# A change to a kernel

A Trainium2 kernel in raw Bass. Each change is traced through the code before it is run; then its result is given, and at the end why.

## The inputs

From the reference program:

~~~python
D_MODEL = 1024
BATCH = 1
SEQ = 256
DEPTH = 1
HEAD_DIM = 64
NSA_HEADS = 8
NSA_KV_GROUPS = 2
NSA_HPG = NSA_HEADS // NSA_KV_GROUPS
NSA_WIDTH = NSA_HEADS * HEAD_DIM
NSA_KV_WIDTH = NSA_KV_GROUPS * HEAD_DIM
CMP_LEN = 32
CMP_STRIDE = 16
CMP_HIDDEN = 2 * HEAD_DIM
SLC_BLOCK = 64
SLC_TOPN = 16
WINDOW = 512
MOBA_HEADS = 8
MOBA_WIDTH = MOBA_HEADS * HEAD_DIM
MOBA_BLOCK = 256
MOBA_TOPK = 3
TOTAL_HEADS = NSA_HEADS + MOBA_HEADS
Q_CHUNK = 32
RMS_EPS = 1e-6
COL_WIDTHS = (NSA_WIDTH, 6 * NSA_KV_WIDTH, 3 * NSA_HEADS, NSA_WIDTH, 3 * MOBA_WIDTH, MOBA_WIDTH, 2 * D_MODEL)
IN_COLS = NSA_WIDTH + 6 * NSA_KV_WIDTH + 3 * NSA_HEADS + NSA_WIDTH + 3 * MOBA_WIDTH + MOBA_WIDTH + 2 * D_MODEL
GRID_W = 64
CTX_LEN = 256
H_A = 8
KV_A = 2
G_A = H_A // KV_A
DH_A = 64
WINDOW_2 = 128
BLOCK = 128
BAND = BLOCK + 2 * WINDOW_2
H_B = 8
NOPE_B = 64
ROPE_B = 32
V_B = 64
Q_RANK = 384
KV_RANK = 256
MLA_SCALE = (NOPE_B + ROPE_B) ** -0.5
W_QA = H_A * DH_A
W_KA = KV_A * DH_A
def setup_inputs(seed=0):
    out = dict(first_inputs(seed))
    for name, value in second_inputs(seed + 1).items():
        if name != "x":
            out[name + "_2"] = value
    return out
def setup_inputs(seed=0):
    import zlib
    import numpy as np
    out = dict(_drawn_inputs(seed))
    spreads = {}
    factors = {'cmp_pe_k': 8.0,
     'ctx_2': 4.127,
     'b_mod_2': 8.0,
     'norm_attn_2': 8.0,
     'norm_ffn_2': 8.0,
     'sink_2': 8.0,
     'q_norm_2': 8.0,
     'kv_norm_2': 8.0,
     'w_q_up_2': 4.202}
    for name, (base, spread) in spreads.items():
        noise = np.random.default_rng([zlib.crc32(name.encode()), seed]).standard_normal(out[name].shape)
        drawn = base * np.exp(spread * noise) if base else spread * noise
        out[name] = __import__('jax').numpy.asarray(drawn.astype(out[name].dtype))
    for name, factor in factors.items():
        out[name] = (out[name] * factor).astype(out[name].dtype)
    return out
~~~

## The kernel

This version passes the check below. Parts that the changes do not touch are left out, as marked.

~~~python
from contextlib import ExitStack
import numpy as np
import concourse.bass as bass
from concourse import mybir
F32 = mybir.dt.float32
F32R = mybir.dt.float32r
ALU = mybir.AluOpType
ACT = mybir.ActivationFunctionType
AX_X = mybir.AxisListType.X
P = 128
S = 256
TOK = S // P
D = 1024
KC = D // P
HD = 64
EPS = 1e-6
FAR = 1e30
# ... lines 18 to 21 left out
CMPW = 16
# ... lines 23 to 30 left out
E = 16
CAP = 32
# ... lines 33 to 35 left out
STREAM = (["W0", "W1", "W2", "W3", "W4", "M0", "WC", "W5", "M1", "W6", "M2", "W7", "M3", "W8", "M4", "W9", "M5",
           "WA", "M6", "W10", "M7", "W11", "M8", "WB", "M9", "C0", "M10", "WO0", "M11", "WO1", "C1", "KU0",
           "X2", "X1", "X0", "QU", "KU1", "OUT0", "OUT1"]
          + [f"{m}{g}.{i}" for g in range(NG) for m in ("G", "U", "D") for i in range(4)])
# ... lines 40 to 42 left out
LATE = {"KU0": 0, "X2": 1, "X1": 0, "X0": 1, "QU": 0, "KU1": 1, "OUT0": 2, "OUT1": 3}
# ... lines 44 to 46 left out
        return EXPERT_CYCLE[(n - N_DENSE) % len(EXPERT_CYCLE)]
    return n % 2 if n < SECOND else LATE.get(STREAM[n], (1, 4, 0)[(n - SECOND) % 3])
BUFFER = [buffer_of(n) for n in range(len(STREAM))]
# ... lines 50 to 56 stand in the diff
         "wa01", "wa11", "gB00", "gB10", "cxT00", "cxT01", "cxT10", "cxT11", "gB01", "gB11",
         "wb00", "wb10", "ck0", "ck1", "wb01", "wb11", "mT00", "mT10", "mT01", "mT11", "modT1",
         "wo00", "cc0", "cc1", "wo10", "clT", "wo01", "wo11", "ckv00", "ckv01", "ckv10", "ckv11", "hT00", "hT01",
         "bG0", "bG1", "modT2", "bF0", "bF1", "hT10", "hT11", "kc0", "kc1", "kc2", "kc3",
# ... lines 61 to 70 left out
LAST_USE = {"W0": "qa1", "W1": "kvs", "W2": "va1", "W3": "qb1", "W4": "kb1", "W5": "vb1", "W6": "za1", "W7": "zb1",
            "W8": "gA10", "W9": "gA11", "W10": "gB10", "W11": "gB11", "WA": "wa11", "WB": "wb11", "WC": "cH",
            "C0": "ck1", "C1": "cc1", "KU0": "ckv11", "WO0": "wo10", "WO1": "wo11", "X2": "xa12", "X1": "xa11",
            "X0": "xa10", "QU": "qu11", "KU1": "xkv11", "OUT0": "ou10", "OUT1": "ou11"}
NSA, WIN, MOBA = range(3)
# ... lines 76 to 78 left out
def schedule():
    out = []
    for name in DENSE:
        for k in range(1, len(SPLIT)):
            if LAST_USE[SPLIT[k - 1]] == name and SPLIT[k] not in SPLIT_AFTER.values():
# ... lines 84 to 87 left out
        if name in SPLIT_AFTER:
            k = SPLIT.index(SPLIT_AFTER[name])
            out.append(("split", (k, sum(i == ("split", (k, q)) for i in out for q in range(4)))))
        if name in MOD_AFTER:
            out.append(("mod", MOD_AFTER[name]))
# ... lines 93 to 110 left out
def build(nc, A, out):
    ctx = ExitStack()
    with ctx:
        def sem(name):
            return ctx.enter_context(nc.semaphore(name))
# ... lines 116 to 130 left out
        tabs = sb("tabs", 4096)
# ... lines 132 to 135 left out
        vc = vvc[:, 1536:6656]
# ... lines 137 to 140 left out
        modr = sb("modr", 1536)
        rope = lat[:, 1792:2176]
        small = sb("small", 1400)
        used = {}
        def view(tensor, start, cols, pattern=None, **sizes):
            v = tensor[:, start:start + cols]
            return v.rearrange(pattern, **sizes) if pattern else v
        def tiny(cols):
            a = used.get("small", 0)
            used["small"] = a + cols
            assert a + cols <= 1400
            return small[:, a:a + cols]
# ... lines 153 to 202 left out
        kvT = view(vc, 0, 512, "p (i s) -> p i s", i=2)
        kv2 = view(vc, 512, 1024, "p (i g s) -> p i g s", i=2, g=2)
        blk = view(vc, 1536, 960, "p (i l n) -> p i l n", i=2, l=LP)
        cE = view(vc, 2496, 256)
        cH = view(vc, 2752, 256)
        hkT = view(vc, 3008, 30)
        hvR = view(vc, 3072, 256, "p (g h n) -> p g h n", g=2, h=4)
        w2k = view(vc, 3328, 128)
        w2v = view(vc, 3456, 64)
        kcD = view(vc, 3520, 32, "p (g n) -> p g n", g=2)
        vcD = view(vc, 3552, 512, "p (g d) -> p g d", g=2)
        cB = view(vc, 4064, 256)
        cM = view(vc, 4320, 256)
        cS = view(vc, 4576, 256)
        cP = view(vc, 512, 512, "p (i h n) -> p i h n", i=4, h=4)
        cPT = view(vc, 1024, 512, "p (i q) -> p i q", i=4)
        pe = view(vc, 4832, 32, "p (i l) -> p i l", i=2)
        spn = sp[:, :].rearrange("p (u b k) -> p u b k", u=2, b=2)
        ptn = pt[:, :].rearrange("p (u b k) -> p u b k", u=2, b=2)
        post = view(vc, 2048, 1024)
        hcT = zz[:, :].rearrange("p (c s) -> p c s", c=KC)
        hfull = hcT
        cn = view(vc, 0, 2048, "p (t d) -> p t d", t=TOK)
# ... lines 226 to 231 left out
        gG = view(vc, 3072, 1024)
        gF = view(vc, 4096, 1024)
        vm = view(vc, 0, 2048, "p (t h d) -> p t h d", t=2 * TOK, h=HB)
# ... lines 235 to 240 left out
        kmT = tabs[:, :].rearrange("p (h s) -> p h s", h=HB)
        wB = view(modr, 0, 1024, "p (t k) -> p t k", t=TOK)
        oT = zz[:, :].rearrange("p (c s) -> p c s", c=KC)
# ... lines 244 to 249 stand in the diff
        oh = view(modr, 0, 1024, "p (t s) -> p t s", t=TOK)
        ohv = view(pt, 0, 1024, "p (t s) -> p t s", t=TOK)
        ohT = view(qk, 4096, 1024, "p (g s) -> p g s", g=NG)
        hE = view(sp, 0, 512)
        hA = view(sp, 512, 512)
        hT = view(sp, 1024, 512)
        yE = view(pt, 0, 1024)
# ... lines 257 to 263 stand in the diff
        kvn = tiny(2)
        sink = tiny(8)
        iota = tiny(CAP)
        wr = tiny(KC * E).rearrange("p (c e) -> p c e", c=KC)
        cc = tiny(2 * KC)
        ccE = tiny(2 * KC)
        csil = tiny(KC * 32).rearrange("p (c v) -> p c v", c=KC)
        gates = tiny(48).rearrange("p (t i) -> p t i", t=TOK)
        ss = tiny(16)
        rs = tiny(16)
        half = tiny(4)
        mx = tiny(8).rearrange("p (u i) -> p u i", u=2)
        nm = tiny(8).rearrange("p (u i) -> p u i", u=2)
        sums = tiny(48).rearrange("p (u i) -> p u i", u=12)
        rc = tiny(48).rearrange("p (u i) -> p u i", u=12)
        cst = tiny(48).rearrange("p (i n) -> p i n", i=3)
        mx2 = tiny(32)
        nm2 = tiny(32)
        sm2 = tiny(32)
        sk2 = tiny(32)
        rc2 = tiny(32)
        scl = tiny(4 * KC).rearrange("p (i c) -> p i c", i=4)
        aff = tiny(32).rearrange("p (t e) -> p t e", t=TOK)
        slt = tiny(32).rearrange("p (t e) -> p t e", t=TOK)
        rst = tiny(8)
        affT = view(pt, 1024, 256)
        work = view(pt, 1280, 256)
        top8 = tiny(8)
# ... lines 292 to 294 left out
        bank = [ctx.enter_context(nc.psum_tensor(f"bank{i}", [P, 512], F32)) for i in range(8)]
        DB = bank[0:2]
        MB = bank[2]
# ... lines 298 to 300 left out
        OB = (VB, MB)
# ... lines 302 to 309 left out
        const_in = sem("const_in")
        nsa_table_in = sem("nsa_table_in")
        moba_table_in = [sem(f"moba_table_in{i}") for i in range(2)]
# ... lines 313 to 320 stand in the diff
        zeroed = sem("zeroed")
        picked = sem("picked")
        kp_zeroed = sem("kp_zeroed")
# ... lines 324 to 335 left out
        mod_kept = sem("mod_kept")
# ... lines 337 to 389 left out
        def D_(name):
            return DB[BANK_OF[name]]
        def filled(eng, name):
            eng.wait_ge(d_ready[BANK_OF[name]], USE_OF[name])
        def kept(eng, name):
            eng.wait_ge(d_free[BANK_OF[name]], USE_OF[name])
# ... lines 396 to 423 left out
        def leave(ins, name):
            ins.then_inc(d_free[BANK_OF[name]], 1)
        def bc(t, n):
            return t.rearrange("p (k n) -> p k n", n=1).to_broadcast([P, t.shape[1], n])
        def over(t, n):
            return t.rearrange("p (n k) -> p n k", n=1).to_broadcast([P, n, t.shape[1]])
# ... lines 430 to 440 left out
        def unit_turned(eng, u, copy):
            eng.wait_ge(u_turn, u + 1)
            if u >= 8:
                eng.wait_ge(u_pv, u // 4 - 1)
# ... lines 445 to 450 stand in the diff
            stream = A["stream"]
            for t in range(TOK):
                eng.dma_start(xn[:, t, :], A["x"][t * P:(t + 1) * P, :]).then_inc(x_in[t], 16)
            for n, name in enumerate(STREAM):
# ... lines 455 to 476 left out
                if name == STREAM[-1]:
                    both = [t_.rearrange("p (e h n) -> p e h n", e=EG, h=2) for t_ in (slot(name), stream[n, :, :])]
                    for h in range(2):
# ... lines 480 to 491 stand in the diff
            eng.wait_ge(out_done, 16 * TOK)
        @block.scalar
        def _(eng):
            act = nc.scalar
            steps = [0]
            def own(ins):
                steps[0] += 1
                ins.then_inc(act_step, 1)
                eng.wait_ge(act_step, steps[0])
            eng.dma_start(ident[:, :], A["ident"]).then_inc(early_in, 16)
            eng.dma_start(gcol, A["norm_pre"]).then_inc(early_in, 16)
            def copy(dst, src, name=None, scale=1.0):
                ins = act.activation(dst, src, ACT.Copy, scale=scale)
                if name:
                    leave(ins, name)
                return ins
# ... lines 508 to 510 left out
                    eng.wait_ge(squares, n_sq[0])
                act.activation(junk, src, ACT.Square, accum_out=ss[:, k:k + 1]).then_inc(squares, 1)
                n_sq[0] += 1
# ... lines 514 to 523 stand in the diff
                eng.dma_start(sink, A["sink"].to_broadcast([P, 8])).then_inc(const_in, 16)
            def turned_mod(name, dst, add, mult):
                filled(eng, name)
                t = int(name[-2])
                for c in range(4):
                    k = 4 + c
                    ins = act.activation(dst[:, k, t * P:(t + 1) * P], D_(name)[:, c * P:(c + 1) * P], ACT.Identity,
                                         bias=add[:, k:k + 1], scale=mult[:, k:k + 1])
                leave(ins, name)
            for kind, n in SCHEDULE:
                if kind == "split":
# ... lines 535 to 540 left out
                    copy(quarter(weight_parts, name, q), quarter(slot(name), name, q)).then_inc(split_a, 1)
                elif kind == "score":
                    u = n
                    eng.wait_ge(maxed, u + 1)
                    for b in range(2):
                        for q in range(TOK):
                            k = spn[:, u % 2, b, P * q:P + S * q]
                            ins = act.activation(k, k, ACT.Exp, bias=nm[:, u % 2, 2 * b + q:2 * b + q + 1],
                                                 accum_out=sums[:, u, 2 * b + q:2 * b + q + 1])
                    ins.then_inc(exps, 1)
                elif kind == "turn":
# ... lines 552 to 555 left out
                    copy(ptn[:, u % 2, 0, :], TB[0][:, 0:CAUSAL]).then_inc(turned_a, 1)
                elif kind == "dense":
# ... lines 558 to 567 left out
                    elif name in ("qa0", "qa1", "qb0", "qb1"):
# ... lines 569 to 572 left out
                        dst = qaT if name[1] == "a" else qbT
                        copy(dst[:, 2 * i:2 * i + 2, :], D_(name)[:, :].rearrange("p (j s) -> p j s", j=2), name, HD ** -0.5)
# ... lines 575 to 577 left out
                    elif name in ("va0", "va1"):
# ... lines 579 to 582 left out
                        if t == 1:
                            eng.wait_ge(const_in, 16 * (len(constants) + 1))
                            act.activation(ccE, cc, ACT.Tanh, scale=0.5).then_inc(cond_tanh, 1)
# ... lines 586 to 591 left out
                    elif name in ("za0", "za1", "zb0", "zb1"):
                        filled(eng, name)
                        dst = za if name[1] == "a" else zb
                        act.activation(dst[:, int(name[2]), :], D_(name)[:, :], ACT.Tanh, scale=0.5)\
                           .then_inc(tanhs, 1)
                    elif name[:2] in ("gA", "gB"):
# ... lines 598 to 601 left out
                        leave(act.activation(eg[:, t, 512 * h:512 * h + 512], D_(name)[:, :], ACT.Tanh, scale=0.5), name)
# ... lines 603 to 608 left out
                    elif name == "cP":
                        filled(eng, name)
                        copy(cPT, D_(name)[:, :].rearrange("p (i q) -> p i q", i=4), name)
                    elif name[:3] in ("yaT", "ybT"):
                        filled(eng, name)
                        t = int(name[3])
                        copy((yaT if name[1] == "a" else ybT)[:, :, t * P:(t + 1) * P], D_(name)[:, :].rearrange("p (c s) -> p c s", c=4), None, 0.5)\
                            .then_inc(high_ready, 1)
                    elif name[:2] == "mT":
                        filled(eng, name)
                        t, h = int(name[2]), int(name[3])
                        copy(uhigh[:, 4 * h:4 * h + 4, t * P:(t + 1) * P],
                             D_(name)[:, :].rearrange("p (c s) -> p c s", c=4), None, 0.5).then_inc(high_ready, 1)
                    elif name in ("cxT01", "cxT11"):
                        turned_mod(name, hcT, mc[:, 1, 0:8], scl[:, 1, :])
                    elif name in ("hT01", "hT11"):
                        turned_mod(name, hfull, mc[:, 0, 0:8], scl[:, 0, :])
                        kept(eng, name)
                        t = int(name[2])
                        copy(uhigh[:, 4:8, t * P:(t + 1) * P], hfull[:, 4:8, t * P:(t + 1) * P]).then_inc(high_ready, 1)
                    elif name in ("ck0", "ck1"):
                        filled(eng, name)
                        copy(pc[:, int(name[2]), 0:256], D_(name)[:, 0:256], name)
                    elif name in ("cc0", "cc1"):
                        filled(eng, name)
                        t = int(name[2])
                        copy(pc[:, t, 256:544], D_(name)[:, 0:288], name)
                        kept(eng, name)
                        sum_squares(pc[:, t, 256:512], 6 + t, pt[:, 0:256])
                    elif name[:2] == "wo":
                        filled(eng, name)
                        t, h = int(name[2]), int(name[3])
                        copy(rn[:, t, 512 * h:512 * h + 512], D_(name)[:, :], name)
                        if h == 1:
                            kept(eng, f"wo{t}0")
                            kept(eng, name)
                            sum_squares(rn[:, t, :], 4 + t, sp[:, 0:D])
# ... lines 646 to 656 stand in the diff
                        w = 512 if h < 2 else 416
                        copy(px[:, t, 512 * h:512 * h + w], D_(name)[:, 0:w], name)
                        if h == 1:
# ... lines 660 to 663 left out
                    elif name in ("qwT0", "qwT1"):
                        filled(eng, name)
                        t = int(name[3])
                        copy(qwT[:, :, t * P:(t + 1) * P], D_(name)[:, :].rearrange("p (j s) -> p j s", j=4), name,
                             HD ** -0.5)
                    elif name[:2] == "qu":
# ... lines 670 to 672 left out
                        copy(qcat[:, t, :, :].rearrange("p h d -> p (h d)")[:, 480 * h:480 * h + w], D_(name)[:, 0:w], name)
                    elif name[:3] in ("ckv", "xkv"):
# ... lines 675 to 678 left out
                        copy(kcat[:, tk, 4 * h:4 * h + 4, 0:NOPE], src[:, :, 0:64])
                        leave(copy(vm[:, tk, 4 * h:4 * h + 4, :], src[:, :, 64:128]), name)
                        if name == "ckv11":
                            eng.wait_ge(x1_ready, 2)
                            sum_squares(xn[:, 1, :], 9, sp[:, 0:D])
                    elif name[:2] in ("qm", "kx", "kc") and int(name[2]) % 2 == 0:
                        filled(eng, name)
                        copy(mla_turned(name), D_(name)[0:QK, :].rearrange("p (h s) -> p h s", h=2), name)
            def soften(u):
                eng.wait_ge(u_neg, u + 1)
                if u < 16:
                    act.activation(sp3[:, u % 3, :], sp3[:, u % 3, :], ACT.Exp, bias=nm2[:, u:u + 1],
                                   accum_out=sm2[:, u:u + 1]).then_inc(u_exp, 1)
                    h = (u // 2) % 2 * 4 + u // 4
                    act.activation(sk2[:, u:u + 1], sink[:, h:h + 1], ACT.Exp, bias=nm2[:, u:u + 1]).then_inc(u_sink, 1)
                else:
                    eng.wait_ge(u_turn, u - 2)
                    act.activation(sp3[:, u % 3, :], SB[u % 2][:, :], ACT.Exp, bias=nm2[:, u:u + 1], scale=MLA_SCALE,
                                   accum_out=sm2[:, u:u + 1]).then_inc(u_exp, 1)
            for r in range(36):
                if r < 32:
                    soften(r)
                if 2 <= r < 34 and not vector_turns(r - 2):
                    unit_turned(eng, r - 2, copy).then_inc(u_turned_a, 1)
                if r % 4 == 2 and r >= 10 or r == 35:
                    p = 7 if r == 35 else (r - 10) // 4
                    eng.wait_ge(u_pv, p + 1)
                    copy(oT[:, p, :], OB[p % 2][:, 0:S]).then_inc(u_out, 1)
            def chosen(src, g):
                for c in range(4):
                    ins = act.activation(xs[:, g % 2, c, :], src[:, c * P:(c + 1) * P], ACT.Identity,
                                         bias=mc[:, 0, 24 + c:25 + c], scale=scl[:, 2, c:c + 1])
                return ins
            for name in TAIL:
# ... lines 713 to 716 left out
                elif name in ("rT01", "rT11"):
                    turned_mod(name, uT, mc[:, 0, 24:32], scl[:, 2, :])
                    if name == "rT11":
                        eng.dma_start(nfin, A["norm_final"].to_broadcast([P, D])).then_inc(fin_in, 16)
# ... lines 721 to 726 left out
            for g in range(NG):
# ... lines 728 to 731 left out
                if g == 0:
                    eng.wait_ge(side_turn, 1)
                    copy(ohT[:, 0:2, :], bank[2][:, :].rearrange("p (g s) -> p g s", g=2)).then_inc(side_a, 1)
# ... lines 735 to 738 left out
                copy(hT, bank[0][:, :], scale=0.5).then_inc(e_hT, 1)
# ... lines 740 to 742 left out
                copy(yE[:, 0:512], bank[2][:, :]).then_inc(e_y, 1)
# ... lines 744 to 747 left out
        def _(eng):
# ... lines 749 to 754 left out
            pool.memset(view(vc, 3520, 544), 0.0).then_inc(zeroed, 1)
            eng.wait_ge(zeroed, 1)
            for n, (k, w) in enumerate([(0, 1), (1, 1), (2, 2), (6, 2), (4, 1), (8, 1), (5, 1), (9, 1), (10, 2), (12, 2),
# ... lines 758 to 761 left out
                if n == 1:
                    eng.wait_ge(blocks_ready, 2)
                    pool.memset(view(vc, 512, 512), 0.0).then_inc(zeroed, 1)
# ... lines 765 to 777 left out
        def _(eng):
# ... lines 779 to 823 left out
            def dense(name):
# ... lines 825 to 912 left out
                elif name[:4] == "modT":
                    r = int(name[4])
                    eng.wait_ge(mod_kept, r + 1)
# ... lines 916 to 1017 left out
            def mod_slot(n):
# ... lines 1019 to 1021 left out
                if n % 4 == 0 and n:
                    eng.wait_ge(mod_kept, n // 4)
# ... lines 1024 to 1272 left out
        def _(eng):
# ... lines 1274 to 1277 left out
            def own(ins):
                steps[0] += 1
                ins.then_inc(dve_step, 1)
                eng.wait_ge(dve_step, steps[0])
            def mean_root(k, w, width, n_squares):
                eng.wait_ge(squares, n_squares)
                dve.tensor_scalar(ss[:, k:k + w], ss[:, k:k + w], 1.0 / width, EPS, ALU.mult, ALU.add).then_inc(means, 1)
# ... lines 1285 to 1297 left out
            def normalise(t, k, n_squares, dst=rn):
                mean_root(k + t, 1, D, n_squares)
                dve.tensor_scalar(dst[:, t, :], xn[:, t, :], rs[:, k + t:k + t + 1], None, ALU.mult).then_inc(normed, 1)
            def block1_norm(t):
# ... lines 1302 to 1304 left out
                dve.tensor_tensor(xn[:, t, :], xn[:, t, :], rn[:, t, :], ALU.add).then_inc(x1_ready, 1)
# ... lines 1306 to 1350 left out
            def unit_mask(u):
# ... lines 1352 to 1359 left out
                for b in range(2):
                    h = j + 4 * b if kind != MOBA else 2 * j + b
                    for q in range(TOK):
                        w = P if q == 0 else S
                        src = SB[1 - q][:, b * w:(b + 1) * w]
                        ins = dve.tensor_tensor_reduce(spn[:, u % 2, b, P * q:P * q + w], src,
                                                       table[:, h, P * q:P * q + w], 1.0, -3e38, ALU.add, ALU.max,
# ... lines 1367 to 1370 left out
            def unit_out(u):
                kind, j = UNITS[u]
                eng.wait_ge(pvs, u + 1)
                own(dve.reciprocal(rc[:, u, :], sums[:, u, :]))
                if kind != MOBA:
                    i = 8 * (kind + 1) + j
                    own(dve.tensor_tensor(rc[:, u, :].rearrange("p (b q) -> p b q", b=2),
                                          rc[:, u, :].rearrange("p (b q) -> p b q", b=2),
                                          gates[:, :, i:i + 5:4].rearrange("p q b -> p b q"), ALU.mult))
                for b in range(2):
                    h = j + 4 * b if kind != MOBA else 2 * j + b
                    for q in range(TOK):
                        o = VB[:, 128 * b + 64 * q:128 * b + 64 * q + 64]
                        r = rc[:, u, 2 * b + q:2 * b + q + 1]
                        dst = (ob if kind == MOBA else oa)[:, q, HD * h:HD * h + HD]
                        if kind == WIN:
                            ins = dve.scalar_tensor_tensor(dst, o, r, dst, ALU.mult, ALU.add)
                        else:
                            ins = dve.tensor_scalar(dst, o, r, None, ALU.mult)
                ins.then_inc(outs, 1)
            n_high = [0]
            def low_part(name, dst, high):
                n_high[0] += 1
                eng.wait_ge(high_ready, n_high[0])
                leave(dve.scalar_tensor_tensor(dst, D_(name)[:, :].rearrange("p (c s) -> p c s", c=4), 0.5, high.bitcast(F32),
                                               ALU.mult, ALU.subtract), name)
            for kind, n in SCHEDULE:
# ... lines 1398 to 1410 left out
                    dve.tensor_copy(ptn[:, u % 2, 1, :], TB[1][:, 0:CAUSAL]).then_inc(turned_b, 1)
                elif kind == "pv":
                    unit_out(n)
# ... lines 1414 to 1420 stand in the diff
                    dve.tensor_tensor(mo[:, 2048:3072], mo[:, 2048:3072], zz[:, 0:1024], ALU.mult).then_inc(ya_ready, 1)
                elif kind == "yb":
                    eng.wait_ge(outs, 12)
                    dve.tensor_tensor(mo[:, 3072:4096], mo[:, 3072:4096], zz[:, 1024:2048], ALU.mult).then_inc(yb_ready, 1)
                elif kind == "context":
                    eng.wait_ge(ctx_in, 16)
                    for t in range(TOK):
                        own(dve.tensor_tensor_reduce(pt[:, 0:D], cn[:, t, :], cn[:, t, :], 1.0, 0.0, ALU.mult,
                                                     ALU.add, ss[:, 2 + t:3 + t]))
                    mean_root(2, 2, D, 2)
# ... lines 1431 to 1433 left out
                elif kind == "dense":
                    name = n
                    if name[:2] == "xT":
# ... lines 1437 to 1440 left out
                        if h == 0:
                            own(dve.tensor_tensor(uhigh[:, 0:4, t * P:(t + 1) * P],
# ... lines 1443 to 1453 left out
                        leave(ins, name)
                    elif name == "kvc":
                        filled(eng, name)
                        leave(dve.tensor_copy(kvT, D_(name)[:, :].rearrange("p (i s) -> p i s", i=2)), name)
                    elif name == "kvs":
                        filled(eng, name)
                        spread_keys(name, D_(name)[:, 0:S], ksD)
                        leave(spread_keys(name, D_(name)[:, S:2 * S], kwD), name)
# ... lines 1462 to 1466 left out
                        t, h = int(name[2]), int(name[3])
                        low_part(name, mlow[:, 4 * h:4 * h + 4, t * P:(t + 1) * P], uhigh[:, 4 * h:4 * h + 4, t * P:(t + 1) * P])
                    elif name == "va1":
# ... lines 1470 to 1476 stand in the diff
                                src = src[:, :, a:a + N_CMP, :, 0].rearrange("p g n l -> p l g n")
                                dst = blk[:, i, 8 * a:8 * a + 8, :].rearrange("p l (g n) -> p l g n", g=2)
                                pos = pe[:, i, 8 * a:8 * a + 8].rearrange("p (l g n) -> p l g n", g=1, n=1)
                                ins = dve.tensor_tensor(dst, src, pos.to_broadcast([P, 8, 2, N_CMP]), ALU.add)
# ... lines 1481 to 1483 left out
                        own(dve.scalar_tensor_tensor(ccE, ccE, 1.0, cc, ALU.add, ALU.mult))
                        dve.tensor_scalar(csil[:, :, 0:2], ccE.rearrange("p (c v) -> p c v", c=KC), 0.5, None, ALU.mult)\
                           .then_inc(cond_ready, 1)
                    elif name in ("kb0", "kb1"):
# ... lines 1488 to 1491 left out
                        leave(dve.tensor_copy(kbD[64:128, 2 * i:2 * i + 2, 1, :], src[64:128]), name)
                    elif name in ("za0", "za1", "zb0", "zb1"):
# ... lines 1494 to 1496 left out
                        leave(dve.scalar_tensor_tensor(z, z, 1.0, D_(name)[:, :], ALU.add, ALU.mult), name)
                    elif name == "cH":
                        eng.wait_ge(c_act, 1)
                        leave(dve.scalar_tensor_tensor(cH[0:30, :], cE[0:30, :], 1.0, D_(name)[0:30, 0:256], ALU.add,
# ... lines 1501 to 1503 left out
                    elif name == "cT":
                        filled(eng, name)
                        dve.tensor_copy(hkT, D_(name)[:, 0:30])
                        for g in range(2):
                            ins = dve.tensor_copy(hvR[:, g, :, 0:15],
                                                  D_(name)[:, 32 + 15 * g:47 + 15 * g].rearrange("p (a n) -> p a n", a=1)
                                                  .to_broadcast([P, 4, 15]))
                        leave(ins, name)
                    elif name == "cK":
# ... lines 1513 to 1519 left out
                        leave(ins, name)
                    elif name == "cS":
                        filled(eng, name)
                        leave(dve.tensor_tensor(cS, D_(name)[:, 0:256], cB, ALU.add), name)
                        kept(eng, name)
                        s3 = cS.rearrange("p (i n) -> p i n", n=CMPW)
                        own(dve.tensor_reduce(cst[:, 0, :], s3, AX_X, ALU.max))
                        dve.tensor_tensor(s3, s3, bc(cst[:, 0, :], CMPW), ALU.subtract).then_inc(c_vec, 1)
                        eng.wait_ge(c_act, 2)
                        own(dve.tensor_tensor(cS, cS, cM, ALU.mult))
                        own(dve.tensor_reduce(cst[:, 0, :], s3, AX_X, ALU.add))
                        own(dve.tensor_scalar(cst[:, 0, :], cst[:, 0, :], 1e-30, None, ALU.max))
                        own(dve.reciprocal(cst[:, 1, :], cst[:, 0, :]))
# ... lines 1533 to 1536 left out
                        own(ins)
                        own(dve.tensor_tensor(s3, s3, bc(cst[:, 0, :], CMPW), ALU.mult))
# ... lines 1539 to 1544 left out
                    elif name in ("cO0", "cO1"):
# ... lines 1546 to 1548 left out
                        leave(dve.tensor_tensor(oa[:, q, :], oa[:, q, :], D_(name)[:, :], ALU.add), name)
                    elif name[:2] == "wa":
# ... lines 1551 to 1553 left out
                        leave(dve.scalar_tensor_tensor(mrow[:, t, 512 * h:512 * h + 512], eg[:, t, 512 * h:512 * h + 512], 1.0,
                                                       D_(name)[:, :], ALU.add, ALU.mult), name)
                    elif name[:2] == "wb":
# ... lines 1557 to 1560 left out
                        leave(dve.scalar_tensor_tensor(e, e, 1.0, D_(name)[:, :], ALU.add, ALU.mult), name)
                        kept(eng, name)
                        m = mrow[:, t, 512 * h:512 * h + 512]
                        dve.tensor_tensor(m, m, e, ALU.add).then_inc(m_ready, 1)
                    elif name[:4] == "modT":
                        r = int(name[4])
                        filled(eng, name)
                        src = D_(name)[:, :].rearrange("p (b j v) -> p v j b", b=4, j=4)
                        for v in range(2):
# ... lines 1570 to 1579 stand in the diff
                            own(ins)
                        if r == 2:
                            own(dve.scalar_tensor_tensor(scl[:, 2, :], mc[:, 0, 32:40], 1.0, nff, ALU.add, ALU.mult))
                    elif name in ("cxT00", "cxT10"):
                        turned_mod(name, hcT, mc[:, 1, 0:8], scl[:, 1, :])
# ... lines 1585 to 1589 left out
                    elif name == "clT":
                        filled(eng, name)
                        for c in range(2):
                            ins = dve.tensor_scalar(lcT[:, c, :], D_(name)[:, c * S:(c + 1) * S], kvn[:, c:c + 1], None, ALU.mult)
                        leave(ins, name)
                        for t in range(TOK):
                            ins = dve.tensor_copy(kcat[:, t, :, NOPE:QK], over(pc[:, t, 512:544], HB))
                        ins.then_inc(cat_ready, 1)
                    elif name[:2] == "wo" and name[3] == "1":
                        t = int(name[2])
# ... lines 1600 to 1611 stand in the diff
                        if h == 0:
                            turned_mod(name, hfull, mc[:, 0, 0:8], scl[:, 0, :])
                            kept(eng, name)
                            own(dve.tensor_copy(uhigh[:, c, q], hfull[:, c, q]))
# ... lines 1616 to 1620 left out
                        if name == "hT01":
# ... lines 1622 to 1626 left out
                    elif name == "kwT":
                        filled(eng, name)
                        eng.wait_ge(kp_zeroed, 1)
                        leave(spread_keys(name, D_(name)[:, :], kP), name)
                        dve.tensor_copy(xv.rearrange("p (t d) -> p t d", t=TOK), px[:, :, VA:VA + P])
                    elif name[:2] in ("lq", "lk"):
                        filled(eng, name)
                        t = int(name[2])
                        dst, w, n_ = (lqT, qn, 3) if name[1] == "q" else (lkT, kvn, 2)
                        leave(dve.tensor_tensor(dst[:, :, t * P:(t + 1) * P],
# ... lines 1637 to 1642 left out
                    elif name[:2] in ("qm", "kx", "kc") and int(name[2]) % 2 == 1:
                        filled(eng, name)
                        leave(dve.tensor_copy(mla_turned(name), D_(name)[0:QK, :].rearrange("p (h s) -> p h s", h=2)),
                              name)
            def unit_max(u):
                q = u % 2
                eng.wait_ge(u_scores, u + 1)
                if u == 0:
                    eng.wait_ge(wmask_in, 16)
                if u < 16:
                    if u >= 3:
                        eng.wait_ge(u_turn, u - 2)
                    ins = dve.tensor_tensor_reduce(sp3[:, u % 3, :], SB[u % 2][:, :], wB[:, q, :], 1.0, -3e38, ALU.add,
# ... lines 1656 to 1667 left out
            def unit_sum(u):
                eng.wait_ge(u_exp, u + 1)
                if u < 16:
                    eng.wait_ge(u_sink, u + 1)
                    dve.tensor_tensor(sm2[:, u:u + 1], sm2[:, u:u + 1], sk2[:, u:u + 1], ALU.add).then_inc(u_summed, 1)
# ... lines 1673 to 1780 left out
def shape_tables():
# ... lines 1782 to 1794 left out
    bias = np.full((P, 2, 4, 2, CMPW), -FAR, np.float32)
# ... lines 1796 to 1805 left out
    def rotary(n):
# ... lines 1807 to 1810 left out
        cos = np.concatenate([c, c], 2).reshape(S, 4 * n)
        sin = np.concatenate([-s, s], 2).reshape(S, 4 * n)
        return [np.concatenate([m[0:P], m[P:S]], 1) for m in (cos, sin)]
    rope = np.concatenate(rotary(16) + rotary(8), 1).astype(np.float32)
    return {
        "ident": np.eye(P, dtype=np.float32), "nsa_table": table(slopes[0::2]), "moba_table": table(slopes[1::2]),
        "cmp_bias": bias.reshape(P, -1), "cmp_mask": mask.reshape(P, -1), "window_mask": win.reshape(P, -1),
        "rope": rope, "iota": np.tile(np.arange(1, CAP + 1, dtype=np.float32), (P, 1)),
    }
def chunks(w):
    return w.reshape(-1, P, w.shape[1]).transpose(1, 0, 2)
def stream_of(a):
    w = a["w_in"][0]
    pair = np.concatenate([np.arange(64) + 64 * h for j in range(4) for h in (j, 4 + j)])
    kv = lambda i: w[:, 512 + 128 * i:640 + 128 * i]
    parts = {"W0": w[:, pair], "W1": np.concatenate([kv(0), kv(1), kv(2), kv(4)], 1),
             "W2": np.concatenate([kv(3), kv(5), w[:, 1280:1304]], 1),
# ... lines 1828 to 1833 left out
    parts |= {"C0": w2[:, 512:768], "C1": np.concatenate([ckv, kr], 1), "X0": w2[:, pair],
              "X1": np.concatenate([w2[:, 512:768], ckv], 1), "X2": np.concatenate([w2[:, 768:1152], kr], 1),
              "WA": a["w_branch_a"][0], "WB": a["w_branch_b"][0], "QU": a["w_q_up_2"][0],
              "KU0": a["w_kv_up_2"][0], "KU1": a["w_kv_up_2"][0]}
    out_rows = np.concatenate([pair, np.arange(512, D)])
# ... lines 1839 to 1841 left out
    flat = {n: chunks(p).reshape(P, -1) for n, p in parts.items()}
    for n, width in WIDTH.items():
        flat[n] = np.pad(chunks(parts[n]), ((0, 0), (0, 0), (0, 512 - width))).reshape(P, -1)
    for n in ("WA", "WB"):
        flat[n] = chunks(parts[n]).reshape(P, 4, 2, 512).transpose(0, 2, 1, 3).reshape(P, -1)
    flat["WC"] = np.concatenate([chunks(a[f"cmp_w1_{k}"][0].reshape(-1, P)).reshape(P, -1) for k in "kv"], 1)
    wm = chunks(a["w_mod_2"][0])
    for n in range(12):
        flat[f"M{n}"] = wm[:, 2 * (n % 4):2 * (n % 4) + 2, 2048 * (n // 4):2048 * (n // 4) + 2048].reshape(P, -1)
    out = np.zeros((len(STREAM), P, SLOT), np.float32)
    for g in range(NG):
        for m, src in (("G", "w_gate_2"), ("U", "w_up_2"), ("D", "w_down_2")):
            e = a[src][0][EG * g:EG * g + EG]
            e = e.reshape(EG, -1, P, e.shape[2]).transpose(2, 0, 1, 3)
            for i in range(4):
                flat[f"{m}{g}.{i}"] = (e[:, :, 2 * i:2 * i + 2] if m != "D" else e[:, :, i]).reshape(P, -1)
    for n, name in enumerate(STREAM):
        out[n, :, :flat[name].shape[1]] = flat[name]
    return out
def host_arrays(a):
# ... lines 1862 to 1872 stand in the diff
    }
def kernel(**inputs):
    import concourse.bacc as bacc
    from concourse.bass_utils import run_bass_kernel_spmd
    a = {k: np.asarray(v) for k, v in inputs.items()}
# ... lines 1878 to 1880 left out
    for name, v in host_arrays(a).items():
        v = np.ascontiguousarray(v)
        arrays[f"in_{name}"] = v
        args[name] = nc.dram_tensor(f"in_{name}", v.shape, mybir.dt.from_np(v.dtype), kind="ExternalInput").ap()
    y = nc.dram_tensor("out_y", (S, D), F32, kind="ExternalOutput").ap()
    build(nc, args, y)
    got = run_bass_kernel_spmd(nc, [arrays], core_ids=[0])
    return got.results[0]["out_y"].reshape(1, S, D)
~~~

## The check

Each version is built for the chip and then run in the instruction-level simulator with its race detector on. The run must end, and the outputs must be finite and agree with the reference within bounds. A version can fail by a data race, a semaphore race, a deadlock, NaN or inf, wrong values, a read of memory that it has not written, or a refusal by the build. The simulator fills memory that was never written with NaN and refuses most reads of bytes that still belong to an earlier tile. The race detector takes semaphore waits and drains, with what follows from them, as order. Queue order serves between TensorE's matmuls and transposes, except in the row-tile case below; on another engine it does not order a compute instruction's write after an earlier compute instruction's read, whatever the distance. It also counts as data races, when nothing orders them, two engines on one PSUM bank and 32-partition quadrant, reads included; two matmuls from different row tiles of one tiling mode into one bank and quadrant; and two Pool instructions in which different Q7 cores both read or both write the same 16 partitions, the cores being counted from each operand's start partition. A wait on an engine's compute instruction covers its earlier compute instructions. Most reads of SBUF or PSUM bytes last written under another tensor's name are refused, padding included.

## Change 1, to the kernel above

~~~diff
--- before.py
+++ after.py
@@ -50,7 +50,7 @@
 TURN = [BUFFER[:n + 1].count(BUFFER[n]) for n in range(len(STREAM))]
 SPLIT = [n for n in STREAM if n in ("WA", "WB", "WO0", "WO1") or n[0] in "WX" and n[1:].isdigit()]
 WIDTH = {"W2": 280, "X2": 416}
-SPLIT_AFTER = {"bG1": "X2", "bF1": "X2", "hT11": "X2", "kc1": "X2"}
+SPLIT_AFTER = {"hT01": "X2", "bG1": "X2", "bF1": "X2", "hT11": "X2"}
 DENSE = ["xT00", "xT01", "xT10", "xT11", "qa0", "qa1", "kvc", "kvs", "va0", "va1",
          "qb0", "qb1", "kb0", "cH", "kb1", "cT", "vb0", "cK", "vb1", "cS", "za0", "za1", "cP", "zb0", "zb1",
          "cO0", "cO1", "gA00", "gA10", "yaT0", "gA01", "yaT1", "gA11", "modT0", "wa00", "ybT0", "wa10", "ybT1",
@@ -244,6 +244,7 @@
         sp3 = sp[:, :].rearrange("p (u k) -> p u k", u=3)
         pT = [view(where, 0, 2048, "p (b i q) -> p b i q", b=2, i=4) for where in (mo, rows)]
         mod = modr[:, :].rearrange("p (r n) -> p r n", r=3)
+        bias = [view(tabs, 3072, 512), view(vc, 3072, 512), view(vc, 3584, 512)]
         pick = view(lat, 0, 512, "p (j q) -> p j q", j=4)
         nfin = gG
         xs = view(tz, 0, 2048, "p (g c s) -> p g c s", g=2, c=KC)
@@ -257,7 +258,6 @@
         gcol = tiny(KC)
         nat = tiny(KC)
         nff = tiny(KC)
-        bmod = tiny(48)
         modc = tiny(96)
         mc = modc.rearrange("p (v q) -> p v q", v=2)
         qn = tiny(3)
@@ -313,8 +313,7 @@
         ctx_in = sem("ctx_in")
         post_in = sem("post_in")
         wmask_in = sem("wmask_in")
-        bg_in = sem("bg_in")
-        bf_in = sem("bf_in")
+        bias_in = [sem(f"bias_in{i}") for i in range(2)]
         fin_in = sem("fin_in")
         out_done = sem("out_done")
         kv2_in = sem("kv2_in")
@@ -445,6 +444,10 @@
             q = u % 2
             return copy(pT[u // 4 % 2][:, u // 2 % 2, :, q * P:(q + 1) * P],
                         TB[u % 2][:, :].rearrange("p (i q) -> p i q", i=4))
+        constants = ((w2k, "w2k"), (w2v, "w2v"), (cB, "cmp_bias"), (cM, "cmp_mask"), (view(vc, 4832, 32), "pe"),
+                     (rope, "rope"), (nat, "norm_attn"), (nff, "norm_ffn"),
+                     (qn, "q_norm"), (kvn, "kv_norm"), (iota, "iota"), (cc, "cond"),
+                     (wr.rearrange("p c e -> p (c e)"), "w_router"))
         block = ctx.enter_context(nc.Block())
         @block.sync
         def _(eng):
@@ -480,12 +483,12 @@
                         eng.dma_start(both[0][:, :, h], both[1][:, :, h]).then_inc((slot_in[b], last_in)[h], 16)
                 if name == "W2":
                     eng.dma_start(tabs[:, 0:8 * CAUSAL], A["nsa_table"]).then_inc(nsa_table_in, 16)
+                    eng.dma_start(tabs[:, 3072:3584], A["mod_bias"][:, 0:512]).then_inc(bias_in[0], 16)
                 if name == "W9":
                     kept(eng, "cO1")
                     eng.dma_start(cn, A["ctx"].rearrange("(t p) d -> p t d", p=P)).then_inc(ctx_in, 16)
                     eng.dma_start(post, A["norm_post"].to_broadcast([P, D])).then_inc(post_in, 16)
-                    eng.dma_start(gG, A["b_mod"][:, 2 * D:3 * D].to_broadcast([P, D])).then_inc(bg_in, 16)
-                    eng.dma_start(gF, A["b_mod"][:, 5 * D:6 * D].to_broadcast([P, D])).then_inc(bf_in, 16)
+                    eng.dma_start(gG, A["mod_bias"][:, 512:1536]).then_inc(bias_in[1], 16)
             for t in range(TOK):
                 eng.wait_ge(y_ready, t + 1)
                 eng.dma_start(out[t * P:(t + 1) * P, :], xn[:, t, :]).then_inc(out_done, 16)
@@ -514,10 +517,6 @@
             for t in range(TOK):
                 eng.wait_ge(x_in[t], 16)
                 sum_squares(xn[:, t, :], t, pt[:, 0:D])
-            constants = ((w2k, "w2k"), (w2v, "w2v"), (cB, "cmp_bias"), (cM, "cmp_mask"), (view(vc, 4832, 32), "pe"),
-                         (rope, "rope"), (nat, "norm_attn"), (nff, "norm_ffn"), (bmod, "b_mod_cols"),
-                         (qn, "q_norm"), (kvn, "kv_norm"), (iota, "iota"), (cc, "cond"),
-                         (wr.rearrange("p c e -> p (c e)"), "w_router"))
             def load_constants():
                 for dst, name in constants:
                     eng.dma_start(dst, A[name]).then_inc(const_in, 16)
@@ -646,11 +645,13 @@
                             if t == 0:
                                 eng.wait_ge(x1_ready, 1)
                                 sum_squares(xn[:, 0, :], 8, sp[:, 0:D])
-                    elif name == "bF1":
-                        kept(eng, "modT2")
-                        kept(eng, "bG0")
-                        kept(eng, "bG1")
-                        eng.dma_start(modr[:, 0:1024], A["window_mask"]).then_inc(wmask_in, 16)
+                    elif name[:2] in ("bG", "bF"):
+                        filled(eng, name)
+                        h = int(name[2])
+                        copy((gG if name[1] == "G" else gF)[:, 512 * h:512 * h + 512], D_(name)[:, :], name)
+                        if name == "bF1":
+                            kept(eng, "modT2")
+                            eng.dma_start(modr[:, 0:1024], A["window_mask"]).then_inc(wmask_in, 16)
                     elif name[:2] == "xa":
                         filled(eng, name)
                         t, h = int(name[2]), int(name[3])
@@ -1414,7 +1415,8 @@
                 elif kind == "mod":
                     if n % 4 == 3:
                         eng.wait_ge(mod_used, n + 1)
-                        dve.tensor_copy(mod[:, n // 4, :], MB[:, :]).then_inc(mod_kept, 1)
+                        eng.wait_ge(bias_in[min(n // 4, 1)], 16)
+                        dve.tensor_tensor(mod[:, n // 4, :], MB[:, :], bias[n // 4], ALU.add).then_inc(mod_kept, 1)
                 elif kind == "ya":
                     eng.wait_ge(outs, 8)
                     kept(eng, "cO1")
@@ -1470,7 +1472,7 @@
                         kept(eng, name)
                         own(dve.tensor_scalar(gates, gates, 0.5, 0.5, ALU.mult, ALU.add))
                         eng.wait_ge(kv2_in, 16 * 4)
-                        eng.wait_ge(const_in, 16 * 15)
+                        eng.wait_ge(const_in, 16 * (len(constants) + 1))
                         for i in range(2):
                             for a in range(2):
                                 src = kv2[:, i, :, :].rearrange("p g (n l r) -> p g n l r", l=8, r=2)
@@ -1570,10 +1572,6 @@
                             ins = dve.tensor_copy(mc[:, v, 16 * r:16 * r + 16].rearrange("p (j b) -> p j b", j=4), src[:, v, :, :])
                         leave(ins, name)
                         kept(eng, name)
-                        for v in range(2):
-                            m = mc[:, v, 16 * r:16 * r + 16]
-                            ins = dve.tensor_tensor(m, m, bmod[:, 16 * r:16 * r + 16], ALU.add)
-                        own(ins)
                         if r == 0:
                             for v in range(2):
                                 ins = dve.scalar_tensor_tensor(scl[:, v, :], mc[:, v, 8:16], 1.0, nat, ALU.add, ALU.mult)
@@ -1600,12 +1598,6 @@
                         block1_norm(t)
                         if t == 0:
                             normalise(0, 8, 6)
-                    elif name[:2] in ("bG", "bF"):
-                        h = int(name[2])
-                        filled(eng, name)
-                        dst = (gG if name[1] == "G" else gF)[:, 512 * h:512 * h + 512]
-                        eng.wait_ge(bg_in if name[1] == "G" else bf_in, 16)
-                        leave(dve.tensor_tensor(dst, D_(name)[:, :], dst, ALU.add), name)
                     elif name[:2] == "hT":
                         t, h = int(name[2]), int(name[3])
                         c, q = slice(4 * h, 4 * h + 4), slice(t * P, (t + 1) * P)
@@ -1862,11 +1854,13 @@
     col = lambda v: np.ascontiguousarray(v.reshape(-1, P).T)
     pe = np.concatenate([a[f"cmp_pe_{k}_"].reshape(LP, P).T for k in "kv"], 1)
     cond = np.stack([col(a["c_2"]), col(a["c_ctx_2"])], 2).reshape(P, -1)
+    mod_bias = np.zeros((4, 32, 3, 512), np.float32)
+    mod_bias[:, 0:2] = a["b_mod_2"][0].reshape(3, 4, 1, 512).transpose(1, 2, 0, 3)
     return {
         "stream": stream_of(a), "x": a["x"][0], "ctx": a["ctx_2"][0],
         "norm_pre": col(a["norm_pre"][0]), "norm_post": a["norm_post"], "norm_attn": col(a["norm_attn_2"][0]),
         "norm_ffn": col(a["norm_ffn_2"][0]), "norm_final": a["norm_final_2"].reshape(1, D),
-        "b_mod": a["b_mod_2"], "b_mod_cols": col(a["b_mod_2"][0]), "q_norm": col(a["q_norm_2"][0]),
+        "mod_bias": mod_bias.reshape(P, -1), "q_norm": col(a["q_norm_2"][0]),
         "kv_norm": col(a["kv_norm_2"][0]), "sink": a["sink_2"], "cond": cond, "pe": pe,
         "w2k": np.concatenate([a["cmp_w2_k"][0]] * 2, 1), "w2v": a["cmp_w2_v"][0],
         "w_router": chunks(a["w_router_2"][0]).reshape(P, -1), **shape_tables(),
~~~

### Trace

1. Hunks in order.
- `SPLIT_AFTER`: keys become hT01, bG1, bF1, hT11; kc1 is dropped.
- `bias`: three views, tabs 3072:3584, vc 3072:3584 and vc 3584:4096.
- `bmod` is removed from `small`.
- `bg_in` and `bf_in` are replaced by two `bias_in` semaphores.
- `constants` moves to build level without bmod.
- The sync queue gains a bias load at W2, and one load into gG at W9 instead of the gG and gF loads.
- The ACT dense branch takes over bG and bF, with the window mask load inside it.
- DVE `mod` becomes an add with `bias[n // 4]`.
- The `const_in` literal becomes `len(constants) + 1`.
- The mc bias add and the DVE bG/bF branch go.
- The host builds `mod_bias`.

2. Split quarters. `schedule()` appends `("split", (k, count))` after each key, where count is the number of X2 quarters already out. DENSE order is hT01, bG0, bG1, modT2, bF0, bF1, hT10, hT11, so the quarters are 0, 1, 2, 3. All four still appear once, and sooner. Could a quarter overwrite `weight_parts` still in use? The weight before X2 in SPLIT is WO1, with last use wo11, and DENSE has wo11 before ckv00, which precedes hT01. Could X2's slot be waiting for something later? X2 takes buffer 1, whose previous holder is WO1, and comes right after KU0 (buffer 0) in the stream. KU0 has its data before ckv00, so the queue has reached X2 soon after. The exact waits of the split (535 to 540, 1398 to 1410) are left out. Nothing printed makes an earlier quarter depend on bG or kc work.

3. Host layout. The old reader is `D_(name)` seen as `(b j v)`, with b=4, j=4, v=32, stored to mc column 16r + 4j + b. Thus partition 32j+v of mod, column n, holds modulation element 2048r + 512j + n. `b_mod_2[0].reshape(3, 4, 1, 512)` has axes r, j, 1, n; the transpose (1, 2, 0, 3) gives j, 1, r, n, shape (4,1,3,512), and it broadcasts into `mod_bias[:, 0:2]` of shape (4,2,3,512). Reshaped to 128 rows, the column is 512r + n. Example r=1, j=2, n=5: element 2048+1024+5 in row 64, column 517. This agrees. Rows v=2..31 receive zero. Both v=0 and v=1 receive the bias, as the removed loop over `v in range(2)` did.

4. Do the loads feed the views? `tabs[:, 3072:3584]` takes columns 0:512, which is r=0. gG is vc 3072:4096 and takes 512:1536, so r=1 falls in 3072:3584 and r=2 in 3584:4096. `bias[n // 4]` for n=3, 7, 11 gives 0, 1, 2, and the waits are `bias_in[0]`, `bias_in[1]`, `bias_in[1]`, each at 16 with one DMA each. No semaphore carries two DMAs.

5. Is tabs 3072:3584 free? tabs has 4096 columns. One head of the table is P+S = 384 columns (`P * q:P * q + w`, w of 128 then 256), and sp's 2·2·384 = 1536 agrees with its three 512 blocks. The NSA table thus ends at 8·384 = 3072, and the bias starts exactly there. kmT covers all of tabs, but it is written by the kc/kx/qm stage, long after n=3. DVE's later `leave`s cover that read. Other views of tabs may be in lines left out; none printed touches those columns.

6. Can mod wait forever? The W2 load is unconditional and precedes M3 in the stream. The W9 load waits `kept(eng, "cO1")` as before, and M7 (stream index 20) is after W9 (15), so the matmuls of n=7 already required that point. No new cycle.

7. Operand legality. `dve.tensor_tensor(mod[...], MB[:, :], bias, ALU.add)` has one PSUM input and one SBUF input, all fp32 with 512 columns, starting at partition 0. The Trainium skill's page on PSUM forbids only two tensor inputs from PSUM for VectorE. The start quadrants agree.

8. gG doubles as bias[1] and bias[2]. ACT writes vc 3584:4096 at bG1. Could DVE's n=11 read of bias[2] come later or be unordered? G is columns 2048:3072 of the modulation, so it needs r=1 only, and bG alone does not imply n=11 is done. M11 stands before WO1, C1 and KU0 in STREAM, which suggests consumption around the wo stage, while MOD_AFTER is left out. If n=11 is before hT00 in DENSE, the DVE `leave` of hT00 follows the read, PE has to have that bank free before refilling it, and ACT's `filled` on the bG names follows PE. That chain closes it. A placement after bG1 would corrupt the bias, but no printed line shows it.

9. Are gate values complete? bG and bF are produced from mod, which now contains the bias, so a plain copy replaces the add. F is 5120:6144, r=2 with j=2,3, also biased. gF has no load now and is written whole by bF0 and bF1 before use. cB, cM, cS and pe in that area were last used in the compression steps, which precede by many bank exchanges.

10. Bank handling of bG/bF. ACT performs `filled`, then `copy(..., name)`, which leaves the bank with one increment. The DVE branch is deleted, so there is still one increment per name. Readers of gG and gF come on DVE after attention; `unit_sum` waits `u_exp`, which ACT increments after these copies, and a wait on an engine's compute instruction covers its earlier compute instructions.

11. Window mask load over modr 0:1024. It must follow PE reads for bG0 and bG1 and for modT. ACT itself waited `filled` for both bG names, and PE had then finished them; modT2 is still waited for by `kept`. bF reads 1024:1536, outside the load. The two removed `kept` waits are replaced by ACT's own `filled` waits.

12. mc without the add. `leave(ins, name)` sits on the second copy, and `kept(eng, name)` follows before scl reads mc 8:16, so the DVE read after write is ordered by a semaphore. For r=2, `scl[:, 2, :]` reads mc 32:40 after the same wait. ACT's reads at rT come after much later DVE signals.

13. Constants count. The old tuple had 14 entries plus sink, 15·16; the new one has 13 plus sink, 14·16. The DVE literal is changed, and ACT's wait is already `len(constants) + 1`. A literal in an omitted line would hang, but none is printed. Every name in the tuple is defined ahead of its new place.

14. Weighing. Layout, counts, bank increments and the mask load all close. The riskiest new access is ACT's write of gG over bias[2]; hT00's `leave` by DVE closes it if n=11 stands where STREAM puts M11. The second risk is an unseen user of tabs 3072:3584. The forecast is that the version passes, with a race there as the main alternative.

Verdict before the run: it passes the check (chance of passing: 80 in 100).

### Result

The version passed the check.

## Why change 1 passed

A near version deadlocked:

~~~text
DeadlockException: Deadlock detected!
simulate(): machine quiescent with 53 timeline(s) still parked — deadlock:
  core 0 I-1051: parked on SemWait { wait: SyncWait { sync_type: semaphore, id: 156, ant_name: Some("blocks_ready"), wait_mode: sem_ge_imm, wait_value: Some(2), wait_reg: None }, receive_overhead_ns: 35 }
  core 0 I-1488: parked on SemWait { wait: SyncWait { sync_type: semaphore, id: 145, ant_name: Some("cond_ready"), wait_mode: sem_ge_imm, wait_value: Some(1), wait_reg: None }, receive_overhead_ns: 29 }
[cut]
~~~

From that version to this one:

~~~diff
--- before.py
+++ after.py
@@ -445,4 +445,8 @@
             return copy(pT[u // 4 % 2][:, u // 2 % 2, :, q * P:(q + 1) * P],
                         TB[u % 2][:, :].rearrange("p (i q) -> p i q", i=4))
+        constants = ((w2k, "w2k"), (w2v, "w2v"), (cB, "cmp_bias"), (cM, "cmp_mask"), (view(vc, 4832, 32), "pe"),
+                     (rope, "rope"), (nat, "norm_attn"), (nff, "norm_ffn"),
+                     (qn, "q_norm"), (kvn, "kv_norm"), (iota, "iota"), (cc, "cond"),
+                     (wr.rearrange("p c e -> p (c e)"), "w_router"))
         block = ctx.enter_context(nc.Block())
         @block.sync
@@ -514,8 +518,4 @@
                 eng.wait_ge(x_in[t], 16)
                 sum_squares(xn[:, t, :], t, pt[:, 0:D])
-            constants = ((w2k, "w2k"), (w2v, "w2v"), (cB, "cmp_bias"), (cM, "cmp_mask"), (view(vc, 4832, 32), "pe"),
-                         (rope, "rope"), (nat, "norm_attn"), (nff, "norm_ffn"),
-                         (qn, "q_norm"), (kvn, "kv_norm"), (iota, "iota"), (cc, "cond"),
-                         (wr.rearrange("p c e -> p (c e)"), "w_router"))
             def load_constants():
                 for dst, name in constants:
@@ -1473,5 +1473,5 @@
                         own(dve.tensor_scalar(gates, gates, 0.5, 0.5, ALU.mult, ALU.add))
                         eng.wait_ge(kv2_in, 16 * 4)
-                        eng.wait_ge(const_in, 16 * 15)
+                        eng.wait_ge(const_in, 16 * (len(constants) + 1))
                         for i in range(2):
                             for a in range(2):
~~~

The place that could most easily break is the DVE wait in the `va1` branch. `load_constants()` issues one DMA per entry plus `sink`, each adding 16 to `const_in`. The old tuple had 14 entries, so 15 DMAs gave 240 and `16 * 15` was met exactly; that protected the passing kernel. Dropping `bmod` leaves 13 entries, 14 DMAs and a final value of 224. The line `eng.wait_ge(const_in, 16 * (len(constants) + 1))` now asks for 224. Moving `constants` above the engine functions lets the DVE function see the name.

The near version kept `16 * 15` and the same 13 entries, so DVE waited for 240. After that wait stand the `blk` writes and `.then_inc(cond_ready, 1)`. The message shows `cond_ready` parked at 1 and `blocks_ready` at 2. The Pool code prints the latter wait; its increment is left out, likely beside the `blk` writes. The printed part of the message does not name the `const_in` wait, but the only functional difference is this value. ACT's own wait already used `len(constants) + 1`.

The deciding rule comes from the code: the increments total 224, below 240. The bias layout and buffer reuse were also exercised by the pass in the simulator; a chip run was not run.

The trace in hindsight. The forecast was right, and step 13 decided it: 13 entries plus `sink` give 14·16 = 224, against 15·16 = 240 before, and the DVE literal was changed with them. Rechecked numbers hold: M7 at stream index 20, W9 at 15, table end 8·384 = 3072, element 3077 in step 3. Steps 2, 5, 8 and 10 leaned on left-out lines: the split waits, other users of `tabs`, `MOD_AFTER`, and the readers of `gG` and `gF`. The pass settles those doubts for the simulator, including the race at `bias[2]` that step 14 kept as the main alternative.

To carry over. When a change removes an entry from a list of DMAs that share one semaphore, recount the increments and compare them with every wait on that semaphore in every engine's code, literals included.
